# A change to a kernel

A Trainium2 kernel in raw Bass. Each change is traced through the code before it is run; then its result is given, and at the end why.

## The inputs

From the reference program:

~~~python
D_MODEL = 1024
BATCH = 1
SEQ = 512
DEPTH = 1
DEC_BATCH = 8
DEC_SEQ = 4
PAST_LEN = 2048
PAGE_SIZE = 128
N_HEADS = 8
HEAD_DIM = 64
D_ATTN = N_HEADS * HEAD_DIM
MOBA_BLOCK = 256
MOBA_TOPK = 3
Q_BLOCK = 128
N_GROUPS = 8
D_SGU = 512
GROUP_DIM = D_SGU // N_GROUPS
CHUNK = 128
N_BUCKETS = 32
MAX_DISTANCE = 128
EPS = 1e-6
LN_EPS = 1e-5
SPLIT_POINTS = (D_ATTN, 2 * D_ATTN, 3 * D_ATTN, 4 * D_ATTN, 4 * D_ATTN + D_SGU, 4 * D_ATTN + 2 * D_SGU, 4 * D_ATTN + 3 * D_SGU, 4 * D_ATTN + 3 * D_SGU + D_MODEL)
D_IN_PROJ = 4 * D_ATTN + 3 * D_SGU + 2 * D_MODEL
kernel_name = 'hybrid_moba_gmlp_decode_step'
_drawn_inputs = setup_inputs
def setup_inputs(seed: int = 0) -> dict:
    key = jax.random.key(seed)
    ks = jax.random.split(key, 18)
    n_pages = PAST_LEN // PAGE_SIZE
    n_used = DEC_BATCH * n_pages
    n_phys = (5 * n_used) // 4
    nrm = jax.random.normal
    f32 = jnp.float32
    x_prompt = nrm(ks[0], (BATCH, SEQ, D_MODEL), f32)
    x_sample = nrm(ks[1], (DEC_BATCH, DEC_SEQ, D_MODEL), f32)
    cache_k = nrm(ks[2], (DEPTH, n_phys, PAGE_SIZE, N_HEADS, HEAD_DIM), f32)
    cache_v = nrm(ks[3], (DEPTH, n_phys, PAGE_SIZE, N_HEADS, HEAD_DIM), f32)
    page_table = jax.random.permutation(ks[4], n_phys)[:n_used].reshape(DEC_BATCH, n_pages).astype(jnp.int32)
    rel_bias = 0.5 * nrm(ks[5], (N_BUCKETS, N_HEADS), f32)
    norm_g = 1.0 + 0.1 * nrm(ks[6], (DEPTH, D_MODEL), f32)
    w_in = nrm(ks[7], (DEPTH, D_MODEL, D_IN_PROJ), f32) * D_MODEL ** -0.5
    sgu_ln_g = 1.0 + 0.1 * nrm(ks[8], (DEPTH, D_SGU), f32)
    sgu_ln_b = 0.02 * nrm(ks[9], (DEPTH, D_SGU), f32)
    w_s = nrm(ks[10], (DEPTH, N_GROUPS, CHUNK, CHUNK), f32) * CHUNK ** -0.5
    b_s = 1.0 + 0.1 * nrm(ks[11], (DEPTH, N_GROUPS, CHUNK), f32)
    w_pa = nrm(ks[12], (DEPTH, D_ATTN, D_MODEL), f32) * D_ATTN ** -0.5
    w_pb = nrm(ks[13], (DEPTH, D_SGU, D_MODEL), f32) * D_SGU ** -0.5
    w_o = nrm(ks[14], (DEPTH, D_MODEL, D_MODEL), f32) * D_MODEL ** -0.5
    final_norm_g = 1.0 + 0.1 * nrm(ks[15], (D_MODEL,), f32)
    return {'x_prompt': x_prompt, 'x_sample': x_sample, 'cache_k': cache_k, 'cache_v': cache_v,
            'page_table': page_table, 'rel_bias': rel_bias, 'norm_g': norm_g, 'w_in': w_in,
            'sgu_ln_g': sgu_ln_g, 'sgu_ln_b': sgu_ln_b, 'w_s': w_s, 'b_s': b_s,
            'w_pa': w_pa, 'w_pb': w_pb, 'w_o': w_o, 'final_norm_g': final_norm_g}
def setup_inputs(seed=0):
    import zlib
    import numpy as np
    out = dict(_drawn_inputs(seed))
    spreads = {}
    factors = {'cache_k': 3.185, 'cache_v': 2.94, 'sgu_ln_b': 2.893, 'b_s': 2.74}
    for name, (base, spread) in spreads.items():
        noise = np.random.default_rng([zlib.crc32(name.encode()), seed]).standard_normal(out[name].shape)
        drawn = base * np.exp(spread * noise) if base else spread * noise
        out[name] = jnp.asarray(drawn.astype(out[name].dtype))
    for name, factor in factors.items():
        out[name] = (out[name] * factor).astype(out[name].dtype)
    return out
~~~

## The kernel

This version passes the check below. Parts that the changes do not touch are left out, as marked.

~~~python
import math
from contextlib import ExitStack
import numpy as np
import concourse.bass as bass
from concourse import mybir
F32 = mybir.dt.float32
F32R = mybir.dt.float32r
I32 = mybir.dt.int32
ALU = mybir.AluOpType
ACT = mybir.ActivationFunctionType
AX = mybir.AxisListType
P = 128
DM = 1024
SEQ = 512
NB = 8
TD = 4
NSR = NB * TD
ROWS = SEQ + NSR
HALF = ROWS // 2
KC = DM // P
NH = 8
HD = 64
DA = NH * HD
PAIRS = DA // P
PAST = 2048
PG = 128
NPG = PAST // PG
PAGES = NB * NPG
TOPK = 3
NBUCK = 32
MAXD = 128
EPS = 1e-6
LN_EPS = 1e-5
UNIT = 8.0
NEG = -1e30
GELU_C = math.sqrt(2.0 / math.pi)
GELU_S = math.sqrt(0.044715)
VLEN = 384
KR = 5
VR_ = 4
KB = 3
N_QKV = 12
T_GA, T_GMA, T_GV, T_GU, T_GB, T_GMB, T_PB, T_PA0, T_PA1, T_WO = 12, 16, 24, 28, 32, 36, 44, 48, 52, 56
COLUMN = (list(range(0, 12)) + list(range(12, 16)) + list(range(28, 36)) + list(range(20, 24))
          + list(range(16, 20)) + list(range(24, 28)) + list(range(36, 44)))
N_TILES = 64
GA, GB, GMA, GU, GV, GMB = 0, 4, 8, 16, 20, 16
LAG = 20
STEPS = 152
def bucket(d):
    d = max(int(d), 0)
    if d < NBUCK // 2:
        return d
    half = NBUCK // 2
    return min(half + int(math.log(d / half) / math.log(MAXD / half) * (NBUCK - half)), NBUCK - 1)
def onehot(dists):
    e = np.zeros((NBUCK, len(dists)), np.float32)
    for n, d in enumerate(dists):
        e[bucket(d), n] += UNIT
        e[NBUCK - 1, n] -= UNIT
    return e
C_ID, C_SUM, C_OWN, C_TRI, C_FLIP = 0, 128, 256, 264, 328
C_KEPT = 328
C_COLS = 456
I_E15, I_ELOC, I_EVEC, I_VMASK, I_LOCM = 0, 512, 640, 1024, 1408
I_COLS = 1664
T_TRIL, T_REP, T_DIAG = 0, 128, 160
T_COLS = 192
# ... lines 69 to 92 left out
def matmuls_before(n):
    if n <= T_PB:
        return 2 * n
    return 2 * T_PB + 4 * min(n - T_PB, 4) + 2 * max(n - T_PA0, 0)
def evictions_before(n):
    if n <= T_PB:
        return n
    return T_PB + 2 * min(n - T_PB, 4) + max(n - T_PA0, 0)
def mix_tile(n):
    return (n - T_PB) % 4
def mix_column(t, x):
    return 4 * (t // 2) + 2 * x + t % 2
def build(nc, x_p, x_s, cache_k, cache_v, page_table, rel_bias, norm_g, w_in, ln_g, ln_b, w_s, b_s, w_pa, w_pb,
          w_o, fin_g, cst, ini, sgc, y_p, y_s, k_p, v_p, k_s, v_s, sgu_s):
    with ExitStack() as ctx:
        top = [(nc.sbuf_base + 31) // 32 * 32]
        def at(name, shape, dt, offset):
            return nc.alloc_sbuf_tensor_at(name, shape, dt, offset=offset)
        def sb(name, shape, dt=F32):
            size = 4 * int(np.prod(shape[1:]))
            off = top[0]
            top[0] += (size + 31) // 32 * 32
            return at(name, shape, dt, off)
        def sem(name):
            return ctx.enter_context(nc.semaphore(name))
        x_at = top[0]
        XH = sb("XH", [P, KC, ROWS], F32R)
        XL = sb("XL", [P, KC, ROWS], F32R)
        WRAW = sb("WRAW", [P, 2, KC, 2 * P])
        WH = sb("WH", [P, 2, KC, P], F32R)
        WL = sb("WL", [P, 2, KC, P], F32R)
        kv_at = top[0]
        KRAW = sb("KRAW", [P, KR, DA])
        KT = sb("KT", [P, KB, PAIRS, 2 * P])
        v_at = top[0]
        VRAW = sb("VRAW", [P, VR_, DA])
        qk_at = top[0]
        QT = sb("QT", [P, PAIRS, ROWS])
        KTS = sb("KTS", [P, PAIRS, ROWS])
        VROW = sb("VROW", [P, 4, DA])
        TPH = sb("TPH", [P, NH, 2 * P])
        APX = sb("APX", [P, 2, SEQ])
        APT = sb("APT", [P, 2, SEQ])
        g_at = top[0]
        G = sb("G", [P, 24, ROWS])
        TG = sb("TG", [P, 2, ROWS])
        CST = sb("CST", [P, C_KEPT])
        PTB = sb("PTB", [1, PAGES], I32)
        QC = sb("QC", [P, NB, PAIRS, 32])
        LOCS = sb("LOCS", [32, NB, 32])
        B15 = at("B15", [P, P], F32, top[0] - 4 * NB * 32)[96:128, :]
        VS = sb("VS", [P, DA])
        SC = sb("SC", [P, 4 * P])
        PT = sb("PT", [P, 4, P])
        SCL = sb("SCL", [32, 32])
        PLT = sb("PLT", [P, 32])
        OTS = sb("OTS", [P, P])
        ATS = sb("ATS", [P, PAIRS, NSR])
        KP = sb("KP", [P, 2, 2])
        R = sb("R", [P, 2, 8])
        GS = sb("GS", [P, 2, 8])
        CM1 = sb("CM1", [P, 8, 8])
        CM2 = sb("CM2", [P, 8, 8])
        RANK = sb("RANK", [P, 8])
        SEL = sb("SEL", [P, 8])
        BMX = sb("BMX", [P, 8])
        M1 = sb("M1", [P, 1])
        NEGM = sb("NEGM", [P, 1])
        OWN = sb("OWN", [P, 2, 4])
        OWS = sb("OWS", [P, 2])
        EB = sb("EB", [P, 2])
        L2 = sb("L2", [P, 3])
        LT = sb("LT", [P, 1])
        RL = sb("RL", [P, 1])
        LMX0 = sb("LMX0", [P, NB])
        LMX = sb("LMX", [P, NB])
        SS = sb("SS", [P, 8])
        MS = sb("MS", [P, 8])
        RSTD = sb("RSTD", [P, 8])
        NHALF = sb("NHALF", [P, 1])
        NMX = sb("NMX", [P, 2])
        PLS = sb("PLS", [P, 2])
        assert top[0] <= nc.sbuf_usable_end, (top[0], nc.sbuf_usable_end)
        o = g_at
        XR = at("XR", [P, 5, DM], F32, o); o += 5 * DM * 4
        GBC = at("GBC", [P, DM], F32, o); o += DM * 4
        JUNK = at("JUNK", [P, DM], F32, o); o += DM * 4
        INI = at("INI", [NBUCK, I_COLS], F32, o); o += I_COLS * 4
        TAB = at("TAB", [NBUCK, NH], F32, o); o += NH * 4
        TB = at("TB", [NBUCK, TD, P], F32, o); o += TD * P * 4
        VEC = at("VEC", [NH, VLEN], F32, o); o += VLEN * 4
        TREV = at("TREV", [P, NH, 2 * P], F32, o); o += NH * 2 * P * 4
        FLIP = at("FLIP", [P, P], F32, o); o += P * 4
        assert o <= g_at + 24 * ROWS * 4
        RS = at("RS", [P, 4, 4, P], F32, g_at + GB * ROWS * 4)
        VT = at("VT", [P, 2, ROWS], F32, g_at + GMA * ROWS * 4)
        RSS = at("RSS", [NSR, 4, P], F32, g_at + (GMA + 2) * ROWS * 4)
        o = qk_at
        YBH = at("YBH", [P, PAIRS, ROWS], F32R, o); o += PAIRS * ROWS * 4
        YBL = at("YBL", [P, PAIRS, ROWS], F32R, o); o += PAIRS * ROWS * 4
        mh_at = o
        VN = at("VN", [P, 4, DA], F32, o); o += 4 * DA * 4
        VNS = at("VNS", [NSR, DA], F32, o); o += DA * 4
        WSR = at("WSR", [P, NH, P], F32, o); o += NH * P * 4
        TZ = at("TZ", [P, 2, PAIRS, P], F32, o - NH * P * 4)
        WST = at("WST", [P, NH, P], F32, o); o += NH * P * 4
        WSB = at("WSB", [NSR, NH, NSR], F32, o); o += NH * NSR * 4
        LNG = at("LNG", [P, DA], F32, mh_at - PAIRS * ROWS * 4)
        LNB = at("LNB", [P, DA], F32, mh_at - PAIRS * ROWS * 4 + DA * 4)
        BSB = at("BSB", [P, PAIRS, P], F32, o)
        SGC = at("SGC", [P, T_COLS], F32, o); o += PAIRS * P * 4
        BST = at("BST", [P, 2, 8], F32, o); o += 64
        assert o <= g_at, (o, g_at)
        MH = at("MH", [P, KC, ROWS], F32R, mh_at)
        ML = at("ML", [P, KC, ROWS], F32R, kv_at)
        assert kv_at + 4 * KC * ROWS <= v_at
        FX = [at(f"FX{r}", [P, DM], F32, (x_at + 8704 + 4096 * r) if r < 2 else (x_at + 17408 + 8704 + 4096 * (r - 2)) if r < 4 else v_at)
              for r in range(5)]
        FG = at("FG", [P, DM], F32, v_at + 4096)
        FJ = at("FJ", [P, DM], F32, g_at + GB * ROWS * 4)
        FT = 16
        BK = [ctx.enter_context(nc.psum_tensor(f"BK{i}", [P, 512], F32)) for i in range(8)]
        SCB, OUT = BK[4], BK[5]
        IDN = CST[:, C_ID:C_ID + P]
        SUM = CST[:, C_SUM:C_SUM + P]
        TRI = CST[:, C_TRI:C_TRI + 64].rearrange("p (n m) -> p n m", n=8)
        vec_d = nc.dram_tensor("vec_scratch", [NH, VLEN], F32, kind="Internal").ap()
# ... lines 220 to 248 left out
        def wait(eng, s, v):
            if v > 0:
                eng.wait_ge(s, v)
        def w_need(m):
            return sum(32 if T_PB <= 2 * i < T_WO else 16 for i in range(m % 2, m + 1, 2))
        def block_of(i):
            return i // 2 % KB, slice(i % 2 * P, i % 2 * P + P)
        block = ctx.enter_context(nc.Block())
        @block.sync
        def _(sp):
# ... lines 259 to 290 left out
            def load_k(i):
                if i % 4 == 0:
                    sp.load(k_regs, PTB[0:1, i:i + 4])
                wait(sp, kt_pe, i - KR + 1)
                page = sp.snap(k_regs[i % 4], min_val=0, max_val=cache_k.shape[1] - 1)
                sp.dma_start(KRAW[:, i % KR, :], cache_k[0, bass.ds(page, 1)].rearrange("a p h d -> (a p) (h d)")).then_inc(k_ld[i % KR], 16)
            def load_v(i):
                if i % 4 == 0:
                    sp.load(v_regs, PTB[0:1, i:i + 4])
                wait(sp, pv_pe, i - VR_ + 1)
                page = sp.snap(v_regs[i % 4], min_val=0, max_val=cache_v.shape[1] - 1)
                sp.dma_start(VRAW[:, i % VR_, :], cache_v[0, bass.ds(page, 1)].rearrange("a p h d -> (a p) (h d)")).then_inc(v_ld[i % VR_], 16)
            for m in range(2, 8):
# ... lines 304 to 308 left out
                if m == 4:
                    for i in range(VR_):
                        load_v(i)
            for t in range(LAG + PAGES - VR_):
                if t + KR < PAGES:
                    load_k(t + KR)
                if t % 8 == 2:
                    load_w(8 + t // 8)
                if t >= LAG:
                    load_v(t - LAG + VR_)
                if t == 84:
                    sp.wait_ge(av_ev, 16)
# ... lines 321 to 331 left out
            for m in range(26, N_TILES // 2):
                load_w(m)
                if m == 26:
                    sp.wait_ge(pv_pe, PAGES)
                    sp.dma_start(FX[4][0:NSR, :], x_s.rearrange("b t d -> (b t) d")).then_inc(fx_ld, 16)
                    sp.dma_start(FG[:], bass.AP(fin_g.tensor, fin_g.offset, [[0, P], [1, DM]])).then_inc(fg_ld, 16)
# ... lines 338 to 347 left out
        def _(pe):
            mm = pe.matmul
            def half(n, h, XA=XH, XB=XL):
                if h == 0:
                    pe.wait_ge(w_lo, n + 1)
                wait(pe, pj_ev[h], evictions_before(n))
                cols = slice(h * HALF, (h + 1) * HALF)
                for k in range(KC):
                    for w, x in ((WH, XA), (WH, XB), (WL, XA)):
                        last = mm(BK[h][:, 0:HALF], w[:, n % 2, k, :], x[:, k, cols], start=(k == 0 and w is WH and x is XA),
                                  stop=(k == KC - 1 and w is WL))
                    if k == KC - 1:
                        last.then_inc(pj, 1)
                    yield
            def branch(n, x, h, bank, seen, XA, XB):
                if h == 0 and x == 0 or n >= T_PA0 and x == 0:
                    pe.wait_ge(w_lo, n + 1)
                pe.wait_ge(pj_ev[bank], seen)
                cols = slice(h * HALF, (h + 1) * HALF)
                for k in range(4):
                    for w, y in ((WH, XA), (WH, XB), (WL, XA)):
                        last = mm(BK[bank][:, 0:HALF], w[:, n % 2, 4 * x + k, :], y[:, k, cols], start=(k == 0 and w is WH and y is XA),
                                  stop=(k == 3 and w is WL))
                    if k == 3:
                        last.then_inc(pj, 1)
                    yield
            def run(g, steps=99):
                for _ in range(steps):
                    if next(g, 0) == 0:
                        break
            pe.wait_ge(cst_ld, 16)
            def turn_x(u):
                r, kk = u // 2, u % 2
                n = P if r < 4 else NSR
                wait(pe, xn_ok, r + 1)
                wait(pe, xt_lo, u - 3)
                for j in range(4):
                    k = 4 * kk + j
                    last = pe.transpose(BK[4 + u % 4][:, j * n:(j + 1) * n], XR[0:n, r, k * P:(k + 1) * P], IDN[0:n, 0:n])
                last.then_inc(xt_pe, 1)
            def rows(n):
                i = n - 4
                pe.wait_ge(pj_ev[0], n + 1)
                pe.wait_ge(pj_ev[1], n + 1)
                wait(pe, rs_ev, i - 1)
                bp, bs = BK[4 + 2 * (i % 2)], BK[5 + 2 * (i % 2)]
                src = KTS[:, n - 4] if n < 8 else VT[:, n % 2]
                for r in range(4):
                    pe.transpose(bp[:, r * P:(r + 1) * P], src[:, r * P:(r + 1) * P], IDN)
                pe.transpose(bs[0:NSR, 0:P], src[:, SEQ:ROWS], IDN).then_inc(rows_pe, 1)
            def flip(x):
                if x == 0:
                    pe.wait_ge(trev_ld, 16)
                    pe.wait_ge(flip_ld, 16)
                    pe.wait_ge(tab_ok, 1)
                wait(pe, tph_ok, x - 1)
                mm(BK[2 + x % 2][:], FLIP[:], TREV[:, 2 * x:2 * x + 2, :], start=True, stop=True).then_inc(flip_pe, 1)
            for u in range(6):
                turn_x(u)
            pe.wait_ge(xt_lo, 6)
            for n in range(N_QKV):
                first = half(n, 0)
                if n == 0:
                    for u in range(6, 10):
                        run(first, 2 if u > 7 else 1)
                        turn_x(u)
                run(first)
                if n == 0:
                    pe.wait_ge(xt_lo, 10)
                if n == 1:
                    pe.wait_ge(tb_ok, 1)
                    for t in range(TD):
                        mm(BK[2][:, 0:P], TB[:, t, :], INI[:, I_E15 + t * P:I_E15 + (t + 1) * P], start=(t == 0), stop=(t == 3))
                    for t in range(TD):
                        mm(BK[3][0:32, 0:32], TB[:, t, 0:32], INI[:, I_ELOC + t * 32:I_ELOC + (t + 1) * 32], start=(t == 0), stop=(t == 3))
                    mm(BK[3][0:NH, 64:64 + VLEN], TAB[:], INI[:, I_EVEC:I_EVEC + VLEN], start=True, stop=True).then_inc(tab_pe, 1)
                if n - 1 >= 4:
                    rows(n - 1)
                if n in (5, 6):
                    flip(2 * (n - 5))
                    flip(2 * (n - 5) + 1)
                if n == 9:
                    pe.wait_ge(qc_ok, 4)
                    pe.wait_ge(tph_ok, 4)
                    for b in range(NB):
                        for c in range(PAIRS):
                            last = mm(BK[3][0:32, b * 32:(b + 1) * 32], QC[:, b, c, :], KTS[:, c, SEQ:ROWS], start=(c == 0), stop=(c == PAIRS - 1))
                    last.then_inc(loc_pe, 1)
                if n == 10:
                    pe.wait_ge(loc_ok, 1)
                    mm(BK[2][:, 0:NB], SUM, LMX0[:], start=True, stop=True).then_inc(lmx_pe, 1)
                run(half(n, 1))
            rows(N_QKV - 1)
            pe.wait_ge(lmx_ok, 1)
            def turn_page(i):
                pe.wait_ge(k_ld[i % KR], 16 * (i // KR + 1))
                if i % 2 == 0:
                    wait(pe, kt_act, i // 2)
                    if i >= 18 and i % 16 == 2:
                        pe.wait_ge(gm_ev, i // 16)
                    if i >= 20 and i % 16 == 4:
                        pe.wait_ge(pt_ev, i // 16)
                    if i >= 38 and i % 16 == 6:
                        pe.wait_ge(ot_ev, i // 16 - 1)
                else:
                    wait(pe, kt_dve, i // 2)
                    if i >= 21 and i % 16 == 5:
                        pe.wait_ge(lm_ev, i // 16)
                for c in range(PAIRS):
                    last = pe.transpose(BK[2 + i % 2][:, c * P:(c + 1) * P], KRAW[:, i % KR, c * P:(c + 1) * P], IDN)
                last.then_inc(kt_pe, 1)
            def page_scores(q):
                b, x = q // 4, q % 4
                pe.wait_ge(kt_act, 2 * q + 2)
                pe.wait_ge(kt_dve, 2 * q + 2)
                if x == 0:
                    wait(pe, ex_ok, b)
                s = x // 2
                for c in range(PAIRS):
                    for y in range(2):
                        j = 2 * (x % 2) + y
                        last = mm(SCB[32 * j:32 * j + 32, s * 256:s * 256 + 256], QC[:, b, c, :], KT[:, (2 * q + y) % KB, c, :],
                                  start=(c == 0), stop=(c == PAIRS - 1))
                last.then_inc(sc_pe, 1)
            def page_values(v):
                b, p = v // NPG, v % NPG
                pe.wait_ge(v_ld[v % VR_], 16 * (v // VR_ + 1))
                if p == 0:
                    pe.wait_ge(pt_ev, b + 1)
                    wait(pe, ots_ok, b)
                j, s = p // 2 % 4, p // 8
                for c in range(PAIRS):
                    last = mm(OUT[32 * c:32 * c + 32, 0:P], PT[:, 2 * s + p % 2, 32 * j:32 * j + 32], VRAW[:, v % VR_, c * P:(c + 1) * P],
                              start=(p == 0), stop=False)
                last.then_inc(pv_pe, 1)
                if p == NPG - 1:
                    pe.wait_ge(lm_ev, b + 1)
                    for c in range(PAIRS):
                        last = mm(OUT[32 * c:32 * c + 32, 0:P], PLT[:], VS[:, c * P:(c + 1) * P], start=False, stop=True)
                    last.then_inc(lv_pe, 1)
            def other_bank(t):
                if t % 2 == 1:
                    pe.wait_ge(kt_act, min(t // 2 + 1, 64))
                else:
                    pe.wait_ge(kt_dve, min(t // 2, 64))
                return BK[2 + (t + 1) % 2]
            def gate_sums(b, t):
                bk = other_bank(t)
                pe.wait_ge(r_ok, b + 1)
                mm(bk[:, 0:16], SUM, R[:], start=True, stop=True).then_inc(gm_pe, 1)
            def turn_probs(b, t):
                bk = other_bank(t)
                pe.wait_ge(ex_ok, b + 1)
                for x in range(4):
                    last = pe.transpose(bk[:, x * P:(x + 1) * P], SC[:, x * P:(x + 1) * P], IDN)
                last.then_inc(pt_pe, 1)
            def turn_local(b, t):
                bk = other_bank(t)
                pe.transpose(bk[0:32, 64:96], SCL[:], IDN[0:32, 0:32])
                mm(bk[:, 0:3], SUM, L2[:], start=True, stop=True, skip_group_check=True).then_inc(lm_pe, 1)
            def turn_out(b, t):
                bk = other_bank(t)
                pe.wait_ge(ots_ok, b + 1)
                pe.wait_ge(pt_ev, min(b + 2, NB))
                pe.transpose(bk[:, 0:P], OTS[:], IDN).then_inc(ot_pe, 1)
            def prompt_scores(i):
                c, y = i // 4, i % 4
                if i == 0:
                    pe.wait_ge(lmx_ok, 1)
                wait(pe, av_ev, i)
                n = (y + 1) * P
                for k0 in range(0, n, 256):
                    k1 = min(k0 + 256, n)
                    for e in range(2):
                        hd = slice(e * HD, (e + 1) * HD)
                        last = mm(BK[6 + e][:, k0:k1], QT[hd, c, y * P:(y + 1) * P], KTS[hd, c, k0:k1], start=True, stop=True)
                last.then_inc(ps_pe, 1)
            def prompt_turn(i):
                pe.wait_ge(ap_ok, 2 * i + 2)
                for e in range(2):
                    for j in range(i % 4 + 1):
                        last = pe.transpose(BK[6 + e][:, j * P:(j + 1) * P], APX[:, e, j * P:(j + 1) * P], IDN)
                last.then_inc(at_pe, 1)
            def prompt_values(i):
                c, y = i // 4, i % 4
                pe.wait_ge(a0_ok, i + 1)
                pe.wait_ge(a1_ok, i + 1)
                for j in range(y + 1):
                    for e in range(2):
                        hd = slice(e * HD, (e + 1) * HD)
                        last = mm(BK[6][hd, 0:P], VROW[:, j, c * P + e * HD:c * P + (e + 1) * HD], APT[:, e, j * P:(j + 1) * P],
                                  start=(j == 0), stop=(j == y))
                last.then_inc(av_pe, 1)
            def turn_mixing():
                pe.wait_ge(sgw_ld, 32)
                for g in range(NH):
                    last = pe.transpose(BK[6 + g // 4][:, g % 4 * P:(g % 4 + 1) * P], WSR[:, g, :], IDN)
                last.then_inc(wst_pe, 1)
            def sample_mixing():
                pe.wait_ge(wst_ok, 1)
                rep = SGC[:, T_REP:T_REP + 32]
                wst = WST[:]
                mm(BK[6][0:32, 0:256], rep, bass.AP(wst.tensor, wst.offset, [list(wst.ap[0]), [P, NH], [0, NB], [1, TD]]),
                   start=True, stop=True).then_inc(wsb_pe, 1)
            def turn_gated(r):
                n = P if r < 4 else NSR
                pe.wait_ge(ge_dve, 8)
                if r < 2:
                    pe.wait_ge(wsb_ok, 1)
                else:
                    pe.wait_ge(vr_ev, r - 1)
                for c in range(PAIRS):
                    last = pe.transpose(BK[6 + r % 2][0:n, c * P:(c + 1) * P], G[:, GV + c, r * P:r * P + n], IDN)
                last.then_inc(vr_pe, 1)
            def spatial(r):
                pe.wait_ge(vn_ok, r + 1)
                pe.wait_ge(vr_ev, min(r + 4, 5))
                wait(pe, z_ev, r - 1)
                bk = BK[6 + (r + 1) % 2]
                for g in range(NH):
                    e, c = g % 2, g // 2
                    if r < 4:
                        last = mm(bk[e * HD:(e + 1) * HD, c * P:(c + 1) * P], VN[:, r, g * HD:(g + 1) * HD], WST[:, g, :],
                                  start=True, stop=True, skip_group_check=True)
                    else:
                        last = mm(bk[e * HD:(e + 1) * HD, c * 32:c * 32 + 32], VNS[:, g * HD:(g + 1) * HD], WSB[:, g, :],
                                  start=True, stop=True, skip_group_check=True)
                last.then_inc(z_pe, 1)
            def filling():
                for n in range(N_QKV, T_PB):
                    yield from half(n, 0)
                    yield from half(n, 1)
                for n in range(T_PB, T_PA0):
                    for x in range(2):
                        for h in range(2):
                            if n == T_PB and x == 0 and h == 0:
                                pe.wait_ge(ybl_ok, 1)
                            yield from branch(n, x, h, h, evictions_before(n) + x, YBH, YBL)
                for n in range(T_PA0, T_PA1):
                    for x in range(2):
                        if n == T_PA0 and x == 0:
                            pe.wait_ge(yal_ok, 1)
                        yield from branch(n, x, 0, x, evictions_before(n), XH, XL)
            fill = filling()
            for t in range(STEPS):
                if t < PAGES:
                    turn_page(t)
                if LAG <= t < LAG + PAGES:
                    page_values(t - LAG)
                run(fill, 2)
                if t % 4 == 0 and 4 <= t <= PAGES:
                    page_scores(t // 4 - 1)
                if t % 16 == 1 and t > 16 and t < 144:
                    gate_sums(t // 16 - 1, t)
                if t % 16 == 3 and t > 16 and t < 144:
                    turn_probs(t // 16 - 1, t)
                if t % 16 == 4 and t > 16 and t < 144:
                    turn_local(t // 16 - 1, t)
                if t % 16 == 5 and t > 32:
                    turn_out(t // 16 - 2, t)
                if t % 4 == 0 and 20 <= t < 84:
                    prompt_turn(t // 4 - 5)
                if t % 4 == 1 and 21 <= t < 85:
                    prompt_values(t // 4 - 5)
                if t % 4 == 2 and 18 <= t < 82:
                    prompt_scores(t // 4 - 4)
                if t == 87:
                    turn_mixing()
                if t == 89:
                    sample_mixing()
                if t in (90, 92, 94, 96, 98):
                    turn_gated((t - 90) // 2)
                if t in (100, 102, 104, 106, 108):
                    spatial((t - 100) // 2)
                run(fill, 2)
            for n in range(T_PA1, T_WO):
                for x in range(2):
                    if n == T_PA1 and x == 0:
                        pe.wait_ge(yal_ok, 2)
                    run(branch(n, x, 1, x, evictions_before(n), XH, XL))
            def out_rows(u):
                kk, r = u // 5, u % 5
                n = P if r < 4 else NSR
                wait(pe, h_ok, u - 3)
                for j in range(4):
                    last = pe.transpose(BK[4 + u % 4][0:n, j * P:(j + 1) * P], G[:, FT + 4 * kk + j, r * P:r * P + n], IDN)
                last.then_inc(fr_pe, 1)
            pe.wait_ge(mx_lo, 16)
            for n in range(T_WO, N_TILES):
                run(half(n, 0, MH, ML))
                if n == T_WO + 4:
                    pe.wait_ge(pj_ev[0], evictions_before(n))
                    pe.wait_ge(pj_ev[1], evictions_before(n))
                    for u in range(5):
                        out_rows(u)
                run(half(n, 1, MH, ML))
            pe.wait_ge(pj_ev[0], evictions_before(N_TILES))
            pe.wait_ge(pj_ev[1], evictions_before(N_TILES))
            for u in range(5, 10):
                out_rows(u)
        @block.scalar
        def _(act):
            def copy(o, i):
                return act.activation(o, i, ACT.Copy)
            def split_hi(n):
                m = n // 2
                act.wait_ge(w_ld[m % 2], w_need(m))
                wait(act, pj, matmuls_before(n - 1) if n > 1 else 0)
                copy(WH[:, n % 2], WRAW[:, m % 2, :, n % 2 * P:(n % 2 + 1) * P]).then_inc(w_hi, 1)
            def squares(r):
                n = P if r < 4 else NSR
                act.wait_ge(x_ld[r], 16)
                wait(act, ss_ok, r)
                act.activation(JUNK[0:n], XR[0:n, r, :], ACT.Square, accum_out=SS[0:n, r:r + 1]).then_inc(ss_ok, 1)
            def x_hi(r):
                n = P if r < 4 else NSR
                for kk in range(2):
                    u = 2 * r + kk
                    act.wait_ge(xt_pe, u + 1)
                    copy(XH[:, 4 * kk:4 * kk + 4, r * P:r * P + n], BK[4 + u % 4][:, 0:4 * n].rearrange("p (k n) -> p k n", k=4)).then_inc(xt_hi, 1)
            squares(0)
            squares(1)
            x_hi(0)
            squares(2)
            x_hi(1)
            split_hi(0)
            x_hi(2)
            squares(3)
            squares(4)
            split_hi(1)
            x_hi(3)
            x_hi(4)
            for n in range(N_QKV):
                for h in range(2):
                    act.wait_ge(pj, 2 * n + h + 1)
                    if n == 8 and h == 0:
                        act.wait_ge(xt_lo, 10)
                    if n >= 10:
                        act.wait_ge(rows_pe, n - 5)
                    cols = slice(h * HALF, (h + 1) * HALF)
                    dst = QT[:, n, cols] if n < 4 else KTS[:, n - 4, cols] if n < 8 else VT[:, n % 2, cols]
                    copy(dst, BK[h][:, 0:HALF]).then_inc(pj_ev[h], 1)
                if n in (5, 6):
                    for x in (2 * (n - 5), 2 * (n - 5) + 1):
                        act.wait_ge(flip_pe, x + 1)
                        copy(TPH[:, 2 * x:2 * x + 2, :], BK[2 + x % 2][:].rearrange("p (h n) -> p h n", h=2)).then_inc(tph_ok, 1)
                split_hi(n + 2)
            def page_out(i):
                act.wait_ge(kt_pe, i + 1)
                wait(act, sc_pe, (i // 2 - KB) // 2 + 1)
                y, cols = block_of(i)
                copy(KT[:, y, :, cols], BK[2][:].rearrange("p (c n) -> p c n", c=PAIRS)).then_inc(kt_act, 1)
            def evict(n, h):
                act.wait_ge(pj, 2 * n + h + 1)
                cols = slice(h * HALF, (h + 1) * HALF)
                src = BK[h][:, 0:HALF]
                if T_GA <= n < T_GMA or T_GB <= n < T_GMB:
                    if T_GB <= n < T_GB + 2 and h == 0:
                        act.wait_ge(ge_dve, 14 + 2 * (n - T_GB))
                    act.activation(TG[:, n % 2, cols], src, ACT.Tanh, scale=0.5).then_inc(tg_ok, 1)
                elif n < T_GV:
                    if n == T_GMA and h == 0:
                        act.wait_ge(rs_st, 16 * 16)
                        act.wait_ge(rs_ev, 8)
                    act.activation(G[:, GMA + n - T_GMA, cols], src, ACT.Tanh, scale=0.5).then_inc(pj_ev[h], 1)
                elif n < T_GU:
                    copy(G[:, GV + n - T_GV, cols], src).then_inc(pj_ev[h], 1)
                elif n < T_GB:
                    copy(G[:, GU + n - T_GU, cols], src).then_inc(pj_ev[h], 1)
                else:
                    j = n - T_GMB
                    if j < 4:
                        act.wait_ge(ug_ok, j + 1)
                    else:
                        act.wait_ge(vr_pe, 5)
                    act.activation(G[:, GMB + j, cols], src, ACT.Tanh, scale=0.5).then_inc(pj_ev[h], 1)
            def gelu_square(g):
                n = T_GV + g
                src = G[:, (GV if g < 4 else GU) + g % 4]
                act.wait_ge(pj_ev[0], n + 1)
                act.wait_ge(pj_ev[1], n + 1)
                wait(act, ge_dve, 2 * g - 2)
                act.activation(TG[:, g % 2], src, ACT.Square, scale=GELU_S).then_inc(ge_act, 1)
            def gelu_tanh(g):
                act.wait_ge(ge_dve, 2 * g + 1)
                act.activation(TG[:, g % 2], TG[:, g % 2], ACT.Tanh, scale=GELU_C).then_inc(ge_act, 1)
            def exponentials(b):
                act.wait_ge(eb_ok, b + 1)
                wait(act, lm_pe, b)
                wait(act, pt_pe, b)
                for s in range(2):
                    act.activation(SC[:, s * 256:(s + 1) * 256], SCB[:, s * 256:(s + 1) * 256], ACT.Exp, bias=EB[:, s:s + 1], scale=1.0 / UNIT,
                                   accum_out=L2[:, s:s + 1])
                act.activation(SCL[:], LOCS[:, b, :], ACT.Exp, bias=NEGM[0:32, :], scale=1.0 / UNIT, accum_out=L2[0:32, 2:3]).then_inc(ex_ok, 1)
            def probs_out(b):
                act.wait_ge(pt_pe, b + 1)
                copy(PT[:], BK[2][:].rearrange("p (x n) -> p x n", x=4)).then_inc(pt_ev, 1)
            def prompt_exp(i):
                n = (i % 4 + 1) * P
                act.wait_ge(pm_ok, i + 1)
                wait(act, at_pe, i)
                for e in range(2):
                    act.activation(APX[:, e, 0:n], BK[6 + e][:, 0:n], ACT.Exp, bias=NMX[:, e:e + 1], scale=1.0 / UNIT,
                                   accum_out=PLS[:, e:e + 1]).then_inc(ae_ok, 1)
            def prompt_out(i):
                n = (i % 4 + 1) * P
                act.wait_ge(at_pe, i + 1)
                wait(act, av_pe, i)
                copy(APT[:, 0, 0:n], BK[6][:, 0:n]).then_inc(a0_ok, 1)
            def mix_high(e):
                n, x, h = T_PA0 + e // 2, e % 2, e // 8
                j = mix_column(mix_tile(n), x)
                cols = slice(h * HALF, (h + 1) * HALF)
                act.wait_ge(mix_ok, e + 1)
                if e == 0:
                    act.wait_ge(sgu_st, 16)
                copy(MH[:, j, cols], G[:, GMA + j, cols]).then_inc(mx_hi, 1)
            for t in range(STEPS):
                n = N_QKV + t // 4
                if t % 4 == 0 and 4 <= t <= 128:
                    evict(n - 1, 1)
                    split_hi(n + 1)
                if t % 4 == 2 and t < 128:
                    evict(n, 0)
                if t % 4 == 0 and t > 128 and t <= 144:
                    split_hi(T_PB + 2 + (t - 132) // 4)
                if t in (146, 148, 150):
                    split_hi(T_PA0 + 2 + (t - 146) // 2)
                if t % 16 == 4 and t > 16 and t < 144:
                    probs_out(t // 16 - 1)
                if t % 2 == 0 and t < PAGES:
                    page_out(t)
                if t % 4 == 1 and 53 <= t < 85:
                    gelu_square((t - 53) // 4)
                if t % 4 == 2 and 54 <= t < 86:
                    gelu_tanh((t - 54) // 4)
                if t % 16 == 2 and t > 16 and t < 144:
                    exponentials(t // 16 - 1)
                if t % 4 == 3 and 19 <= t < 83:
                    prompt_exp(t // 4 - 4)
                if t % 4 == 0 and 20 <= t < 84:
                    prompt_out(t // 4 - 5)
                if t == 111:
                    act.wait_ge(yb_ok, 5)
                    copy(YBH[:], G[:, GB:GB + 4, :]).then_inc(ybh_ok, 1)
                if t == 130:
                    act.wait_ge(av_ev, 16)
                    act.wait_ge(pj, matmuls_before(T_PB))
                    copy(XH[:, 0:4, 0:SEQ], G[:, GA:GA + 4, 0:SEQ]).then_inc(yah_ok, 1)
                if t >= 145:
                    mix_high(t - 145)
            mix_high(7)
            act.wait_ge(ya_ok, 1)
            copy(XH[:, 0:4, SEQ:ROWS], G[:, GA:GA + 4, SEQ:ROWS]).then_inc(yah_ok, 1)
            for n in range(T_PA1, T_WO):
                split_hi(n + 1)
                for x in range(2):
                    mix_high(8 + 2 * (n - T_PA1) + x)
            for n in range(T_WO, N_TILES):
                if n + 1 < N_TILES:
                    split_hi(n + 1)
                for h in range(2):
                    act.wait_ge(pj, matmuls_before(n) + h + 1)
                    copy(G[:, FT + n - T_WO, h * HALF:(h + 1) * HALF], BK[h][:, 0:HALF]).then_inc(pj_ev[h], 1)
            for r in range(5):
                n = P if r < 4 else NSR
                act.wait_ge(h_ok, 5 + r + 1)
                wait(act, fss_ok, r)
                act.activation(FJ[0:n], FX[r][0:n, :], ACT.Square, accum_out=SS[0:n, r:r + 1]).then_inc(fss_ok, 1)
        @block.vector
        def _(dve):
            chain = [0]
            def link(ins):
                ins.then_inc(dchain, 1)
                chain[0] += 1
                dve.wait_ge(dchain, chain[0])
            def f32(t):
                return t.bitcast(F32)
            def split_lo(n):
                dve.wait_ge(w_hi, n + 1)
                dve.tensor_tensor(WL[:, n % 2], WRAW[:, n // 2 % 2, :, n % 2 * P:(n % 2 + 1) * P], f32(WH[:, n % 2]), ALU.subtract).then_inc(w_lo, 1)
# ... lines 829 to 836 left out
            def mean_square(r):
                n = P if r < 4 else NSR
                dve.wait_ge(ss_ok, r + 1)
                dve.tensor_scalar(MS[0:n, r:r + 1], SS[0:n, r:r + 1], 1.0 / DM, EPS, ALU.mult, ALU.add).then_inc(ms_ok, 1)
            def normalise(r):
                n = P if r < 4 else NSR
                if r == 0:
                    dve.wait_ge(gbc_ld, 16)
                dve.wait_ge(rstd_ok, r + 1)
                dve.scalar_tensor_tensor(out=XR[0:n, r, :], in0=XR[0:n, r, :], scalar=RSTD[0:n, r:r + 1], in1=GBC[0:n], op0=ALU.mult,
                                         op1=ALU.mult).then_inc(xn_ok, 1)
            def x_lo(r):
                n = P if r < 4 else NSR
                for kk in range(2):
                    u = 2 * r + kk
                    dve.wait_ge(xt_hi, u + 1)
                    dst = slice(r * P, r * P + n)
                    dve.tensor_tensor(XL[:, 4 * kk:4 * kk + 4, dst], BK[4 + u % 4][:, 0:4 * n].rearrange("p (k n) -> p k n", k=4),
                                      f32(XH[:, 4 * kk:4 * kk + 4, dst]), ALU.subtract).then_inc(xt_lo, 1)
# ... lines 856 to 879 left out
            def rows_out(n):
                i = n - 4
                bp, bs = BK[4 + 2 * (i % 2)], BK[5 + 2 * (i % 2)]
                dve.wait_ge(rows_pe, i + 1)
                if n < 8:
                    dve.tensor_copy(RS[:, n % 4], bp[:].rearrange("p (r n) -> p r n", r=4))
                    dve.tensor_copy(RSS[:, n % 4], bs[0:NSR, 0:P]).then_inc(rs_ev, 1)
                else:
                    vc = slice((n - 8) * P, (n - 7) * P)
                    dve.tensor_copy(VROW[:, :, vc], bp[:].rearrange("p (r n) -> p r n", r=4))
                    dve.tensor_copy(VS[0:NSR, vc], bs[0:NSR, 0:P]).then_inc(rs_ev, 1)
# ... lines 891 to 909 left out
            def page_out(i):
                dve.wait_ge(kt_pe, i + 1)
                wait(dve, sc_pe, (i // 2 - KB) // 2 + 1)
                y, cols = block_of(i)
                dve.tensor_copy(KT[:, y, :, cols], BK[3][:].rearrange("p (c n) -> p c n", c=PAIRS)).then_inc(kt_dve, 1)
            def silu(n, h):
                k = n - T_GA if n < T_GMA else 4 + n - T_GB
                if n == T_GB and h == 0:
                    dve.wait_ge(rs_st, 16 * 16)
                dve.wait_ge(tg_ok, 2 * k + h + 1)
                cols = slice(h * HALF, (h + 1) * HALF)
                g = (GA + n - T_GA) if n < T_GMA else (GB + n - T_GB)
                dve.scalar_tensor_tensor(out=G[:, g, cols], in0=TG[:, n % 2, cols], scalar=1.0, in1=BK[h][:, 0:HALF], op0=ALU.add,
                                         op1=ALU.mult).then_inc(pj_ev[h], 1)
            def gelu_inner(g):
                src = G[:, (GV if g < 4 else GU) + g % 4]
                dve.wait_ge(ge_act, 2 * g + 1)
                dve.scalar_tensor_tensor(out=TG[:, g % 2], in0=TG[:, g % 2], scalar=1.0, in1=src, op0=ALU.add, op1=ALU.mult).then_inc(ge_dve, 1)
            def gelu_outer(g):
                src = G[:, (GV if g < 4 else GU) + g % 4]
                dve.wait_ge(ge_act, 2 * g + 2)
                dve.scalar_tensor_tensor(out=src, in0=TG[:, g % 2], scalar=1.0, in1=src, op0=ALU.add, op1=ALU.mult).then_inc(ge_dve, 1)
            def gate_product(c):
                dve.wait_ge(pj_ev[0], T_GB + c + 1)
                dve.wait_ge(pj_ev[1], T_GB + c + 1)
                dve.wait_ge(ge_dve, 2 * (4 + c) + 2)
                dve.tensor_tensor(G[:, GB + c], G[:, GB + c], G[:, GU + c], ALU.mult).then_inc(ug_ok, 1)
            def block_sums(b):
                dve.wait_ge(sc_pe, 4 * b + 4)
                sc = SCB[:].rearrange("p (s n) -> p s n", s=2)
                link(dve.tensor_reduce(KP[:, 0, :], sc, AX.X, ALU.add))
                last_page = SCB[96:128, 3 * P:4 * P]
                link(dve.tensor_tensor(last_page, last_page, B15, ALU.add))
                link(dve.tensor_reduce(KP[:, 1, :], sc, AX.X, ALU.max))
                own, kp = CST[:, C_OWN:C_OWN + 8], KP[:]
                dve.tensor_tensor(R[:].rearrange("p k (s j) -> p k s j", s=2), bass.AP(own.tensor, own.offset, [list(own.ap[0]), [0, 2], [4, 2], [1, 4]]),
                                  bass.AP(kp.tensor, kp.offset, [list(kp.ap[0]), [2, 2], [1, 2], [0, 4]]), ALU.mult).then_inc(r_ok, 1)
# ... lines 947 to 965 left out
            def local_out(b):
                dve.wait_ge(lm_pe, b + 1)
                dve.tensor_copy(PLT[0:32, :], BK[3][0:32, 64:96])
                dve.tensor_reduce(LT[:], BK[3][:, 0:3], AX.X, ALU.add).then_inc(lm_ev, 1)
                dve.wait_ge(lm_ev, b + 1)
                link(dve.reciprocal(RL[:], LT[:]))
            def scale_out(b):
                dve.wait_ge(lv_pe, b + 1)
                dve.tensor_scalar(OTS[:], OUT[:, 0:P], RL[:], None, ALU.mult).then_inc(ots_ok, 1)
            def sample_out(b):
                dve.wait_ge(ot_pe, b + 1)
                src = BK[2][:, 0:P]
                for e in range(2):
                    rr = slice(e * HD, (e + 1) * HD)
                    s = BK[2][rr, 4 * e:4 * e + 4]
                    last = dve.tensor_copy(ATS[rr, :, TD * b:TD * b + TD], bass.AP(s.tensor, s.offset, [list(s.ap[0]), [40, PAIRS], [1, TD]]))
                last.then_inc(ot_ev, 1)
# ... lines 983 to 996 left out
            def prompt_norm(i):
                n = (i % 4 + 1) * P
                dve.wait_ge(ae_ok, 2 * i + 2)
                link(dve.reciprocal(PLS[:], PLS[:]))
                for e in range(2):
                    dve.tensor_scalar(APX[:, e, 0:n], APX[:, e, 0:n], PLS[:, e:e + 1], None, ALU.mult).then_inc(ap_ok, 1)
            def prompt_out(i):
                n = (i % 4 + 1) * P
                dve.wait_ge(at_pe, i + 1)
                wait(dve, av_pe, i)
                dve.tensor_copy(APT[:, 1, 0:n], BK[7][:, 0:n]).then_inc(a1_ok, 1)
            def prompt_gate(i):
                c, y = i // 4, i % 4
                dve.wait_ge(av_pe, i + 1)
                if y == 0:
                    dve.wait_ge(pj_ev[0], T_GA + c + 1)
                    dve.wait_ge(pj_ev[1], T_GA + c + 1)
                g = G[:, GA + c, y * P:(y + 1) * P]
                dve.tensor_tensor(g, BK[6][:, 0:P], g, ALU.mult).then_inc(av_ev, 1)
            def mask_mixing():
                dve.wait_ge(wst_pe, 1)
                tr = SGC[:, T_TRIL:T_TRIL + P]
                trb = bass.AP(tr.tensor, tr.offset, [list(tr.ap[0]), [0, 4], [1, P]])
                for x in range(2):
                    last = dve.tensor_tensor(WST[:, 4 * x:4 * x + 4, :], BK[6 + x][:].rearrange("p (g n) -> p g n", g=4), trb, ALU.mult)
                last.then_inc(wst_ok, 1)
            def mask_sample_mixing():
                dve.wait_ge(wsb_pe, 1)
                dg = SGC[0:32, T_DIAG:T_DIAG + 32]
                dve.tensor_tensor(WSB[:], BK[6][0:32, 0:256].rearrange("p (g n) -> p g n", g=NH),
                                  bass.AP(dg.tensor, dg.offset, [list(dg.ap[0]), [0, NH], [1, 32]]), ALU.mult).then_inc(wsb_ok, 1)
            def norm_rows(r):
                n = P if r < 4 else NSR
                bk = BK[6 + r % 2]
                dst = VN[:, r, :] if r < 4 else VNS[:]
                dve.wait_ge(vr_pe, r + 1)
                if r == 0:
                    dve.wait_ge(ln_ld, 32)
                link(dve.bn_stats(BST[0:n, 0, 0:6], bk[0:n, :]))
                link(dve.bn_aggr(BST[0:n, 1, 0:2], BST[0:n, 0, 0:6]))
                dve.tensor_scalar(MS[0:n, r:r + 1], BST[0:n, 1, 1:2], 4.0 * LN_EPS, None, ALU.add).then_inc(var_ok, 1)
                dve.scalar_tensor_tensor(out=dst, in0=bk[0:n, :], scalar=BST[0:n, 1, 0:1], in1=LNG[0:n], op0=ALU.subtract, op1=ALU.mult).then_inc(vr_ev, 1)
            def norm_scale(r):
                n = P if r < 4 else NSR
                dst = VN[:, r, :] if r < 4 else VNS[:]
                dve.wait_ge(vrs_ok, r + 1)
                dve.wait_ge(vr_ev, r + 1)
                dve.scalar_tensor_tensor(out=dst, in0=dst, scalar=RSTD[0:n, r:r + 1], in1=LNB[0:n], op0=ALU.mult, op1=ALU.add).then_inc(vn_ok, 1)
            def spatial(r):
                dve.wait_ge(z_pe, r + 1)
                if r == 0:
                    dve.wait_ge(bs_ld, 32)
                    dve.wait_ge(ug_ok, 4)
                bk = BK[6 + (r + 1) % 2]
                if r < 4:
                    tz, gb = TZ[:, r % 2], G[:, GB:GB + 4, r * P:(r + 1) * P]
                    dve.tensor_tensor(tz, bk[:].rearrange("p (c n) -> p c n", c=PAIRS), BSB[:], ALU.add).then_inc(z_ev, 1)
                else:
                    tz, gb = TZ[:, 0, :, 0:32], G[:, GB:GB + 4, SEQ:ROWS]
                    bsv = BSB[:, :, 0:TD]
                    dve.tensor_tensor(tz.rearrange("p c (b t) -> p c b t", t=TD), bk[:, 0:128].rearrange("p (c b t) -> p c b t", c=PAIRS, t=TD),
                                      bass.AP(bsv.tensor, bsv.offset, [list(bsv.ap[0]), [P, PAIRS], [0, NB], [1, TD]]), ALU.add).then_inc(z_ev, 1)
                dve.wait_ge(z_ev, r + 1)
                dve.scalar_tensor_tensor(out=gb, in0=tz, scalar=0.5, in1=gb, op0=ALU.mult, op1=ALU.mult).then_inc(yb_ok, 1)
            def mixed_b(e):
                n, x, h = T_PB + e // 4, e % 4 // 2, e % 2
                dve.wait_ge(pj, matmuls_before(T_PB) + e + 1)
                g = G[:, GMB + mix_column(mix_tile(n), x), h * HALF:(h + 1) * HALF]
                dve.scalar_tensor_tensor(out=g, in0=g, scalar=1.0, in1=BK[h][:, 0:HALF], op0=ALU.add, op1=ALU.mult).then_inc(pj_ev[h], 1)
            def mixed_a(e):
                n, x, h = T_PA0 + e // 2, e % 2, e // 8
                j = mix_column(mix_tile(n), x)
                cols = slice(h * HALF, (h + 1) * HALF)
                dve.wait_ge(pj, matmuls_before(T_PA0) + e + 1)
                if e == 0:
                    dve.wait_ge(pj_ev[0], evictions_before(T_PA0))
                    dve.wait_ge(pj_ev[1], evictions_before(T_PA0))
                g = G[:, GMA + j, cols]
                dve.scalar_tensor_tensor(out=g, in0=g, scalar=1.0, in1=BK[x][:, 0:HALF], op0=ALU.add, op1=ALU.mult).then_inc(pj_ev[x], 1)
                dve.wait_ge(pj_ev[x], evictions_before(n) + 1)
                dve.tensor_tensor(g, g, G[:, GMB + j, cols], ALU.add).then_inc(mix_ok, 1)
            def mix_low(e):
                n, x, h = T_PA0 + e // 2, e % 2, e // 8
                j = mix_column(mix_tile(n), x)
                cols = slice(h * HALF, (h + 1) * HALF)
                dve.wait_ge(mx_hi, e + 1)
                dve.tensor_tensor(ML[:, j, cols], G[:, GMA + j, cols], f32(MH[:, j, cols]), ALU.subtract).then_inc(mx_lo, 1)
            for t in range(STEPS):
# ... lines 1085 to 1097 left out
                if t % 16 == 5 and t >= 20 and t < 144:
                    local_out(t // 16 - 1)
                if t % 2 == 1 and t < PAGES:
                    page_out(t)
                if t % 4 == 2 and 22 <= t < 86:
# ... lines 1103 to 1159 left out
            def residual(u):
                kk, r = u // 5, u % 5
                n = P if r < 4 else NSR
                dve.wait_ge(fr_pe, u + 1)
                if u == 0:
                    dve.wait_ge(fx_ld, 16 * 5)
                hx = FX[r][0:n, 512 * kk:512 * kk + 512]
                dve.scalar_tensor_tensor(out=hx, in0=BK[4 + u % 4][0:n, :], scalar=0.25, in1=hx, op0=ALU.mult, op1=ALU.add).then_inc(h_ok, 1)
# ... lines 1168 to 1187 left out
            def f32(t):
                return t.bitcast(F32)
            def inverse_root(r, ready, done):
                n = P if r < 4 else NSR
                pool.wait_ge(ready, r + 1)
                wait(pool, done, r)
                pool.tensor_tensor(RSTD[0:n, r:r + 1], MS[0:n, r:r + 1], NHALF[0:n], ALU.pow).then_inc(done, 1)
# ... lines 1195 to 1220 left out
_INS = ["x_prompt", "x_sample", "cache_k", "cache_v", "page_table", "rel_bias", "norm_g", "w_in", "sgu_ln_g", "sgu_ln_b",
        "w_s", "b_s", "w_pa", "w_pb", "w_o", "final_norm_g"]
_OUTS = [(1, SEQ, DM), (NB, TD, DM), (1, 1, SEQ, NH, HD), (1, 1, SEQ, NH, HD), (1, NB, TD, NH, HD), (1, NB, TD, NH, HD), (1, NB, TD, DA)]
def kernel(**inputs):
# ... lines 1225 to 1230 left out
    for name, a in named:
        arrays[f"in_{name}"] = a
        args.append(nc.dram_tensor(f"in_{name}", a.shape, mybir.dt.from_np(a.dtype), kind="ExternalInput").ap())
    for i, shape in enumerate(_OUTS):
        args.append(nc.dram_tensor(f"out_{i}", shape, F32, kind="ExternalOutput").ap())
# ... lines 1236 to 1239 left out
~~~

## The check

Each version is built for the chip and then run in the instruction-level simulator with its race detector on. The run must end, and the outputs must be finite and agree with the reference within bounds. A version can fail by a data race, a semaphore race, a deadlock, NaN or inf, wrong values, a read of memory that it has not written, or a refusal by the build. The simulator fills memory that was never written with NaN and refuses most reads of bytes that still belong to an earlier tile. The race detector takes semaphore waits and drains, with what follows from them, as order. Queue order serves between TensorE's matmuls and transposes, except in the row-tile case below; on another engine it does not order a compute instruction's write after an earlier compute instruction's read, whatever the distance. It also counts as data races, when nothing orders them, two engines on one PSUM bank and 32-partition quadrant, reads included; two matmuls from different row tiles of one tiling mode into one bank and quadrant; and two Pool instructions in which different Q7 cores both read or both write the same 16 partitions, the cores being counted from each operand's start partition. A wait on an engine's compute instruction covers its earlier compute instructions. Most reads of SBUF or PSUM bytes last written under another tensor's name are refused, padding included.

## Change 1, to the kernel above

~~~diff
--- before.py
+++ after.py
@@ -592,11 +592,6 @@
             for t in range(STEPS):
                 if t < PAGES:
                     turn_page(t)
-                if LAG <= t < LAG + PAGES:
-                    page_values(t - LAG)
-                run(fill, 2)
-                if t % 4 == 0 and 4 <= t <= PAGES:
-                    page_scores(t // 4 - 1)
                 if t % 16 == 1 and t > 16 and t < 144:
                     gate_sums(t // 16 - 1, t)
                 if t % 16 == 3 and t > 16 and t < 144:
@@ -607,19 +602,23 @@
                     turn_out(t // 16 - 2, t)
                 if t % 4 == 0 and 20 <= t < 84:
                     prompt_turn(t // 4 - 5)
-                if t % 4 == 1 and 21 <= t < 85:
-                    prompt_values(t // 4 - 5)
-                if t % 4 == 2 and 18 <= t < 82:
-                    prompt_scores(t // 4 - 4)
                 if t == 87:
                     turn_mixing()
                 if t == 89:
                     sample_mixing()
                 if t in (90, 92, 94, 96, 98):
                     turn_gated((t - 90) // 2)
+                if LAG <= t < LAG + PAGES:
+                    page_values(t - LAG)
+                if t % 4 == 1 and 5 <= t <= PAGES + 1:
+                    page_scores((t - 1) // 4 - 1)
+                if t % 4 == 1 and 21 <= t < 85:
+                    prompt_values(t // 4 - 5)
+                if t % 4 == 2 and 18 <= t < 82:
+                    prompt_scores(t // 4 - 4)
                 if t in (100, 102, 104, 106, 108):
                     spatial((t - 100) // 2)
-                run(fill, 2)
+                run(fill, 4)
             for n in range(T_PA1, T_WO):
                 for x in range(2):
                     if n == T_PA1 and x == 0:
~~~

### Trace

1. The diff, in order, all in the tensor queue's `for t in range(STEPS)` loop.
- Hunk 1 removes three things from behind `turn_page(t)`: `page_values(t - LAG)` (OUT = BK[5], PT, VRAW, `pv_pe`), `run(fill, 2)` (BK[0]/BK[1], `pj`), and `page_scores(t // 4 - 1)` at t = 4, 8, ..., 128 (SCB = BK[4], KT, `sc_pe`).
- Hunk 2 puts `page_values` after `turn_gated`. It adds `page_scores((t - 1) // 4 - 1)` at t = 5, 9, ..., 129, and moves `prompt_values` and `prompt_scores` behind these. The last `run(fill, 2)` becomes `run(fill, 4)`.
- No shape, address or semaphore name changes. No wait inside a helper changes. Only the queue order does.

2. Indices of the moved scores. `(t - 1) // 4 - 1` gives q = 0 at t = 5, 1 at 9, 2 at 13, 3 at 17, and 31 at 129. All 32 quarters are still issued once, at t = 4q + 5 instead of 4q + 4.

3. Do the KT slots run dry with scores one step later? KT has KB = 3 slots, and both evictors use `wait(..., sc_pe, (i // 2 - KB) // 2 + 1)`.
- Pages 6 and 8 need `sc_pe` 1, met by t = 5; `turn_page(8)` at t = 8 needs `kt_act` 4, which includes page 6.
- Page 10 needs (5-3)//2+1 = 2, from t = 9; it is required by `turn_page(12)`.
- Page 14 needs (7-3)//2+1 = 3, from t = 13; it is required by `turn_page(16)`.
- Page 16 needs (8-3)//2+1 = 3 as well.
Every count up to t = 16 is available from scores already queued, so this ring does not stop the queue.

4. Does the fill fall behind the scalar evictions? A `half` yields 8 times, and each t still takes 4 steps. Through t = 1 there are 8 steps, one half, which `evict(n, 0)` at t = 2 needs. Through t = 15 there are 64 steps, eight halves, tiles 12 to 15; `evict(15, 1)` at t = 16 needs exactly that. The fill keeps pace.

5. Who consumes the scores first? `gate_sums(b, t)` runs at t = 16b + 17, and its place in the body is right after `turn_page`. It has `pe.wait_ge(r_ok, b + 1)`. The printed increment of `r_ok` is the last instruction of `block_sums(b)` on the vector queue, whose first line is `dve.wait_ge(sc_pe, 4 * b + 4)`. Question: has the tensor queue issued the fourth score of group b before it stops at `r_ok`?

6. First trip, b = 0, t = 17. The queue order is now `turn_page(17)`, `gate_sums(0, 17)`, then the removed block's new home: `page_scores(3)`.
- Scores issued by then are q = 0, 1, 2 at t = 5, 9, 13, so `sc_pe` = 3.
- `other_bank(17)` asks `kt_act` 9, that is pages 0 to 16; page 16 needs only `sc_pe` 3 (step 3), so this wait passes.
- `pe.wait_ge(r_ok, 1)` then needs `block_sums(0)`, which needs `sc_pe` 4.
- `sc_pe` 4 comes only from `last.then_inc(sc_pe, 1)` in `page_scores(3)`, behind this very wait in the same instruction stream.
In the old order `page_scores(3)` was issued at t = 16, ahead of `gate_sums(0, 17)`, so the cycle was open there.

7. Could the tensor engine reach past the blocked wait? The Trainium skill says its reorder window only pulls weight loads ahead of running matmuls, and matmuls start and complete in program order. `page_scores(3)` carries its own matmuls and its own increment, so it cannot go first. The call site of `block_sums` is left out; wherever it stands, its printed wait on 4 holds.

8. Middle and last trips have the same shape. For b = 3, t = 65: `sc_pe` 16 is required, and q = 15 is issued at t = 65 behind `gate_sums(3, 65)`. For b = 7, t = 129: 32 is required, and q = 31 is issued behind the wait. They are never reached.

9. Anything wrong before t = 17? `page_values` starts at t = 20 and `prompt_scores` at 18, so neither move has acted yet. For q = 0 to 3 `page_scores` keeps its `kt_act` and `kt_dve` waits; `ex_ok` is asked as 0 for group 0, and SCB's first exponentials need group 0's later results. No new unordered pair on BK[4] appears in t = 5 to 13.

10. Weighing: the closed cycle at t = 17 (tensor on `r_ok`, vector on `sc_pe` 4, tensor) is certain on every schedule and comes before any other moved call. The run is expected to stop there with engines waiting on each other.

Verdict before the run: it deadlocks (chance of passing: 2 in 100).

### Result

The version deadlocked.

~~~text
DeadlockException: Deadlock detected!
simulate(): machine quiescent with 14 timeline(s) still parked — deadlock:
  Core 0: DVE waits for PE, PE waits for DVE.
  Core 0: DVE is stuck at I-9071 (TensorReduce, kernel.py:939): sc_pe (Sem152) is 3 and must be >= 4. PE I-3505 (Matmult, kernel.py:469) would add 1, but comes 9 instructions after I-3495, where PE is stuck; 28 more instructions would add to it.
  Core 0: PE is stuck at I-3495 (Matmult, kernel.py:497): r_ok (Sem153) is 0 and must be >= 1. DVE I-9077 (TensorTensor, kernel.py:944) would add 1, but comes 3 instructions after I-9071, where DVE is stuck; 7 more instructions would add to it.
  Core 0: PL is stuck at I-10336 (TensorTensor, kernel.py:1193): var_ok (Sem189) is 0 and must be >= 1. DVE I-9783 (TensorScalarPtr, kernel.py:1036) would add 1, but comes 418 instructions after I-9071, where DVE is stuck; 4 more instructions would add to it.
  C
~~~

## Trying a fix

Step 6 found it: PE at `r_ok` 0, needing 1, and DVE at `sc_pe` 3, needing 4. The delayed call sets it off. Each group's closing `page_scores` must precede `gate_sums`; one step earlier also precedes `prompt_turn`, which may wait behind `block_sums`.

~~~diff
--- before.py
+++ after.py
@@ -593,4 +593,6 @@
                 if t < PAGES:
                     turn_page(t)
+                if t % 16 == 0 and 16 <= t <= PAGES:
+                    page_scores(t // 4 - 1)
                 if t % 16 == 1 and t > 16 and t < 144:
                     gate_sums(t // 16 - 1, t)
@@ -611,5 +613,5 @@
                 if LAG <= t < LAG + PAGES:
                     page_values(t - LAG)
-                if t % 4 == 1 and 5 <= t <= PAGES + 1:
+                if t % 4 == 1 and t % 16 != 1 and 5 <= t < PAGES:
                     page_scores((t - 1) // 4 - 1)
                 if t % 4 == 1 and 21 <= t < 85:
~~~

Quarters 3, 7 to 31 go out at t = 16, 32 to 128, the other 24 keep the delayed place, and `sc_pe` still reaches 32 in order. A hidden risk is PT: `turn_probs` now precedes the last `page_values` of the previous group. The scalar queue's `pj` waits at t = 36 to 116, and in `split_hi` at 132, still cover those reads. Left-out vector call sites remain the main doubt, so passing is likely. Chance of passing: 86 in 100.

The patched version passed the check.

The run confirms that the closing score ahead of `gate_sums` cures the deadlock; the patched version was not run on a chip. The reason given about `prompt_turn` guesses at the left-out call site of `block_sums`. The patch gives up the one-step delay for 8 of 32 quarters, and puts those ahead of `page_values` in the loop body. Moving `gate_sums` behind the delayed scores, untried, might have kept the delay for all 32.

## Why change 1 failed

The deciding rule comes from the code's semaphore counts: a wait can pass only if every increment that it needs from its own engine's queue, directly or through another engine, is queued ahead of it. Before the change, the closing score stood one step before each group's `gate_sums`. A chip would hang too: the Trainium skill says the tensor queue pulls only weight loads ahead, and matmuls stay in program order.

The trace in hindsight. Step 6 decided it, and step 7 rightly kept `page_scores(3)` from overtaking the wait. One clause of step 10 is false: it puts the stop before any other moved call, but the moved `page_scores(0)` to `page_scores(2)` ran at t = 5, 9 and 13, and the merged `run(fill, 4)` from t = 0. The verdict does not rest on it. Recounted, these hold: the KT thresholds in step 3, the eight halves by t = 15 in step 4, and t = 65 and 129 in step 8.

Step 7 left the call site of `block_sums` open, since it is not printed. The result shows DVE stuck in that very reduce. The claim in step 9 about BK[4] rests partly on unprinted vector lines; the patched version, which keeps the first three scores at t = 5, 9 and 13, ran without a reported race.

To carry over. When a producer moves later in one engine's queue, check that no wait now ahead of it there needs its increment, directly or through another engine; recount that semaphore at each such wait. A wait that earlier increments satisfy may stay ahead of it.
